# A change to a kernel

A Trainium2 kernel in Tile. Each change is traced through the code before it is run; then its result is given, and at the end why.

## The inputs

From the reference program:

~~~python
D_MODEL = 2048
BATCH = 1
SEQ = 256
DEPTH = 2
N_MIXERS = 2
N_MLSTM = (DEPTH + 1) // 2
N_GDN = DEPTH // 2
CHUNK = 64
EPS = 1e-6
ML_H = 4
ML_DV = D_MODEL // ML_H
ML_DQK = ML_DV // 2
GATE_SOFTCAP = 15.0
GK_H = 16
GV_H = 32
GD_K = 128
GD_V = 128
CONV_K = 4
MEM_LEN = 256
XA_H = 4
XA_DH = 128
D_FF = 4 * D_MODEL
ML_SPLITS = np.cumsum([ML_H * ML_DQK, ML_H * ML_DQK, ML_H * ML_DV, ML_H * ML_DV, ML_H]).tolist()
ML_IN = 2 * ML_H * ML_DQK + 2 * ML_H * ML_DV + 2 * ML_H
GDN_QKV = 2 * GK_H * GD_K + GV_H * GD_V
GDN_SPLITS = np.cumsum([GDN_QKV, GV_H * GD_V, GV_H]).tolist()
GDN_IN = GDN_QKV + GV_H * GD_V + 2 * GV_H
kernel_name = "hybrid_mlstm_gdn_memxattn_sandwich"
_drawn_inputs = setup_inputs
def setup_inputs(seed: int = 0) -> dict:
    key = jax.random.key(seed)
    ks = jax.random.split(key, 24)
    f32 = jnp.float32
    def nrm(k, shape, fan_in):
        return jax.random.normal(k, shape, f32) * (fan_in ** -0.5)
    def gain(k, shape):
        return 1.0 + 0.02 * jax.random.normal(k, shape, f32)
    dt = jnp.exp(jax.random.uniform(ks[20], (N_GDN, GV_H), f32) * (math.log(0.1) - math.log(0.001)) + math.log(0.001))
    return {
        "x": jax.random.normal(ks[0], (BATCH, SEQ, D_MODEL), f32),
        "mem": jax.random.normal(ks[1], (BATCH, MEM_LEN, D_MODEL), f32),
        "norm_g": gain(ks[2], (DEPTH, 6, D_MODEL)),
        "mem_norm_g": gain(ks[3], (D_MODEL,)),
        "w_mem_kv": nrm(ks[4], (D_MODEL, 2 * XA_H * XA_DH), D_MODEL),
        "w_xq": nrm(ks[5], (DEPTH, D_MODEL, XA_H * XA_DH), D_MODEL),
        "w_xo": nrm(ks[6], (DEPTH, XA_H * XA_DH, D_MODEL), XA_H * XA_DH),
        "w_up": nrm(ks[7], (DEPTH, D_MODEL, D_FF), D_MODEL),
        "w_down": nrm(ks[8], (DEPTH, D_FF, D_MODEL), D_FF),
        "mlstm_w_in": nrm(ks[9], (N_MLSTM, D_MODEL, ML_IN), D_MODEL),
        "mlstm_b_gates": jnp.concatenate([0.1 * jax.random.normal(ks[10], (N_MLSTM, ML_H), f32),
                                          3.0 + 3.0 * jax.random.uniform(ks[11], (N_MLSTM, ML_H), f32)], axis=-1),
        "mlstm_head_g": gain(ks[12], (N_MLSTM, ML_H * ML_DV)),
        "mlstm_w_out": nrm(ks[13], (N_MLSTM, ML_H * ML_DV, D_MODEL), ML_H * ML_DV),
        "gdn_w_in": nrm(ks[14], (N_GDN, D_MODEL, GDN_IN), D_MODEL),
        "gdn_conv_w": nrm(ks[15], (N_GDN, CONV_K, GDN_QKV), CONV_K),
        "gdn_a_log": jnp.log(jax.random.uniform(ks[16], (N_GDN, GV_H), f32, 1.0, 16.0)),
        "gdn_dt_bias": dt + jnp.log(-jnp.expm1(-dt)),
        "gdn_norm_g": gain(ks[17], (N_GDN, GD_V)),
        "gdn_w_out": nrm(ks[18], (N_GDN, GV_H * GD_V, D_MODEL), GV_H * GD_V),
    }
def setup_inputs(seed=0):
    import zlib
    import numpy as np
    out = dict(_drawn_inputs(seed))
    spreads = {}
    factors = {}
    for name, (base, spread) in spreads.items():
        noise = np.random.default_rng([zlib.crc32(name.encode()), seed]).standard_normal(out[name].shape)
        drawn = base * np.exp(spread * noise) if base else spread * noise
        out[name] = __import__('jax').numpy.asarray(drawn.astype(out[name].dtype))
    for name, factor in factors.items():
        out[name] = (out[name] * factor).astype(out[name].dtype)
    return out
~~~

## The kernel

This version passes the check below. Parts that the changes do not touch are left out, as marked.

~~~python
from contextlib import ExitStack
import concourse.bass as bass
from concourse import mybir
from concourse.masks import make_identity
from concourse._compat import with_exitstack
F32 = mybir.dt.float32
F32R = mybir.dt.float32r
AF = mybir.ActivationFunctionType
ALU = mybir.AluOpType
AX = mybir.AxisListType
PSUM = bass.MemoryType.PSUM
P = 128
T = 256
D = 2048
KB = D // P
UK = 4
UN = 512
EPS = 1e-6
ML_H, ML_DQK, ML_DV = 4, 256, 512
CAP = 15.0
GV_H, GK_H = 32, 16
GDN_QKV, GDN_Z = 8192, 4096
XA_H, XA_DH = 4, 128
D_FF = 8192
NQ = 4
FQ = D_FF // NQ
COL_MEM, COL_HEAD, COL_GDN, COL_CONV = 192, 208, 224, 256
SOLVE_FROM = 6
class Weights:
    def __init__(self, tc, ctx, ahead, bufs):
        self.nc = tc.nc
        self.raw = ctx.enter_context(tc.tile_pool(name="wraw", bufs=bufs[0]))
        self.hi = ctx.enter_context(tc.tile_pool(name="whi", bufs=bufs[1]))
        self.lo = ctx.enter_context(tc.tile_pool(name="wlo", bufs=bufs[2]))
        self.plan, self.ready, self.ahead, self.done, self.taken = [], [], ahead, 0, 0
    def add(self, key, w, k0, kn, n0, nn, tall=False):
        kk, un = (kn, P) if tall else (UK * P, UN)
        for n in range(n0, n0 + nn, un):
            w_n = min(un, n0 + nn - n)
            for k in range(k0, k0 + kn, kk):
                self.plan.append((key, w[k : min(k + kk, k0 + kn), n : n + w_n]))
    def begin(self, place=None):
        nc = self.nc
        if self.done == len(self.plan):
            return []
        key, src = self.plan[self.done]
        k, n = src.shape
        kb, i = k // P, self.done
        un = UN * UK // kb
        if place:
            hi, lo = zip(*(place(j) for j in range(kb)))
        else:
            ht = self.hi.tile([P, kb, un], F32R, tag="hi", name=f"hi{i}")
            lt = self.lo.tile([P, kb, un], F32R, tag="lo", name=f"lo{i}")
            hi, lo = ([t[:, j, :] for j in range(kb)] for t in (ht, lt))
        halves = []
        hb = kb // 2
        for k0 in range(0, kb, hb):
            raw = self.raw.tile([P, hb, un], F32, tag="raw", name=f"raw{i}_{k0}")
            nc.sync.dma_start(raw[:, :, :n], src[k0 * P : (k0 + hb) * P, :].rearrange("(kb p) n -> p kb n", p=P))
            def split(k0=k0, raw=raw):
                if kb == KB and n < P:
                    h_, l_ = ht[:, k0 : k0 + hb, 0:n], ht[:, k0 : k0 + hb, n : 2 * n]
                    a = nc.scalar.copy(h_, raw[:, :, :n])
                    return a, nc.vector.tensor_tensor(l_, raw[:, :, :n], h_, ALU.subtract)
                if place:
                    for j in range(hb):
                        h_ = hi[k0 + j][:, :n]
                        a = nc.scalar.copy(h_, raw[:, j, :n])
                        v = nc.vector.tensor_tensor(lo[k0 + j][:, :n], raw[:, j, :n], h_, ALU.subtract)
                    return a, v
                h_, l_ = ht[:, k0 : k0 + hb, :n], lt[:, k0 : k0 + hb, :n]
                a = nc.scalar.copy(h_, raw[:, :, :n])
                return a, nc.vector.tensor_tensor(l_, raw[:, :, :n], h_, ALU.subtract)
            halves.append(split)
        self.ready.append((key, hi, lo, kb, n))
        self.done += 1
        return halves
    def prefetch(self, n):
        while self.done < min(len(self.plan), self.taken + n):
            for half in self.begin():
                half()
    def take(self, key, ahead=None):
        self.prefetch(ahead or self.ahead)
        k, hi, lo, kb, n = self.ready[self.taken]
        assert k == key, (k, key)
        self.ready[self.taken] = None
        self.taken += 1
        return hi, lo, kb, n
@with_exitstack
def trunk(ctx: ExitStack, tc, x, mem, norm_g, mem_norm_g, w_mem_kv, w_xq, w_xo, w_up, w_down,
# ... lines 92 to 94 left out
    V, S, G, PE = nc.vector, nc.scalar, nc.gpsimd, nc.tensor
    const = ctx.enter_context(tc.tile_pool(name="const", bufs=1))
    ws = Weights(tc, ctx, ahead=2, bufs=(4, 2, 2))
    acts = ctx.enter_context(tc.tile_pool(name="acts", bufs=1))
    tmp = ctx.enter_context(tc.tile_pool(name="tmp", bufs=2))
    small = ctx.enter_context(tc.tile_pool(name="small", bufs=2))
    ps = ctx.enter_context(tc.tile_pool(name="ps", bufs=1, space=PSUM))
# ... lines 102 to 128 left out
    ident = const.tile([P, P], F32, name="ident")
    make_identity(nc, ident)
    ones = const.tile([P, P], F32, name="ones")
    G.memset(ones, 1.0)
    warm = const.tile([P, 1], F32, name="warm")
    eps_t = const.tile([P, 1], F32, name="eps_t")
    G.memset(eps_t, EPS)
    def mask(name, op, mult):
        m = const.tile([P, P], F32, name=name)
        G.memset(m, 1.0)
        G.affine_select(out=m, in_=m, compare_op=op, fill=0.0, base=0, pattern=[[mult, P]], channel_multiplier=-mult)
        return m
    tri_le, tri_lt, tri_gt = mask("tri_le", ALU.is_ge, 1), mask("tri_lt", ALU.is_gt, 1), mask("tri_gt", ALU.is_gt, -1)
    def behind(ins, *others):
        for o in others:
            tc.add_manual_dep(ins.ins, o.ins.name, mybir.DependencyInfo(
                mybir.DependencyClass.NoSync, mybir.DependencyReason.DATA), reason="issue order")
    cols = const.tile([P, 512], F32, name="cols")
    rows = acts.tile([P, 4, P], F32, tag="h15", name="rows")
# ... lines 148 to 150 left out
    bg = const.tile([P, 8], F32, name="bg")
# ... lines 152 to 157 left out
    def gain(l, s, kb):
        c = (l * 6 + s) * 16 + kb
        return cols[:, c : c + 1]
    def psum(name):
        return ps.tile([P, 512], F32, tag="ps", bufs=3, name=name)
    def acc(name):
        return ps.tile([P, 512], F32, tag="acc", bufs=5, name=name)
    def t256(name, bufs=4):
        return tmp.tile([P, T], F32, tag="t256", bufs=bufs, name=name)
# ... lines 167 to 179 left out
    class Rms:
        def __init__(self, name):
            self.ss, self.name = small.tile([P, 2, 4], F32, tag="ss" + name, name="ss" + name), name
        def add(self, src, t, c):
            junk = tmp.tile([P, 512], F32, tag="pair", bufs=3, name="junk")
            return S.activation(junk, src, AF.Square, accum_out=self.ss[:, t, c : c + 1])
        def sums(self):
            r = small.tile([P, 2], F32, tag="s" + self.name, name="s" + self.name)
            V.tensor_reduce(r, self.ss, AX.X, ALU.add)
            return r
        def rstd(self):
            r = self.sums()
            rsqrt(r, r, 1.0 / D, eps_t)
            return r
    def split_into(dst, src, scale=None):
        if scale is None:
            a = S.copy(dst[:, 0:T], src)
            return a, V.tensor_tensor(dst[:, T:], src, dst[:, 0:T], ALU.subtract)
        a = S.activation(dst[:, 0:T], src, AF.Copy, scale=scale)
        return a, V.scalar_tensor_tensor(dst[:, T:], src, scale, dst[:, 0:T], ALU.mult, ALU.subtract)
    def add_square(sums, src, first, eng):
        if first:
            S.activation(sums, src, AF.Square)
        else:
            sq = t256("sq")
            S.activation(sq, src, AF.Square)
            eng.tensor_tensor(sums, sums, sq, ALU.add)
    def token_sums(parts, name):
        p_ = psum(name)
        for i, s_ in enumerate(parts):
            for t in range(2):
                PE.matmul(p_[:, 2 * t : 2 * t + 2], s_[:, t * P : (t + 1) * P], ones[:, 0:2], start=(i == 0 and t == 0),
                          stop=(i == len(parts) - 1), skip_group_check=True)
        return p_[:, 0:4:2]
    def rsqrt(dst, src, scale, bias):
        S.activation(dst, src, AF.Sqrt, bias=bias, scale=scale)
        V.reciprocal(dst, dst)
    def spread(dst, col0, col1):
        for t, c in enumerate((col0, col1)):
            PE.matmul(dst[:, t * P : (t + 1) * P], c.to_broadcast([P, P]), ident, start=True, stop=True)
    class Bank:
        def __init__(self, t, wide):
            self.t, self.wide = t, wide
    def extra_unit(u0):
        while ws.done < ws.taken + 2:
            for half in ws.begin():
                half()
        def place(j):
            return [acts.tile([P, UN], F32R, tag=f"u{u0 + 4 * i + j}", name=f"xw{i}{j}") for i in range(2)]
        for half in ws.begin(place):
            half()
# ... lines 231 to 260 left out
    def prod_tall(key, srcs, n_fb, evac, before=None):
        for f in range(n_fb):
            if before:
                before(f)
            hi, lo, nk, n = ws.take(key)
            a = acc(f"{key}{f}")
            for k in range(nk):
                PE.matmul(a[:, 0:T], hi[k], srcs[k][:, 0:T], start=(k == 0), stop=False)
                PE.matmul(a[:, 0:T], hi[k], srcs[k][:, T:], start=False, stop=False)
                m = PE.matmul(a[:, 0:T], lo[k], srcs[k][:, 0:T], start=False, stop=(k == nk - 1))
            evac(f, Bank(a, False))
        return m
    def prod_few(key, srcs):
        hi, _, nk, n = ws.take(key)
        a = acc(key)
        for k in range(nk):
            PE.matmul(a[: 2 * n], hi[k][:, : 2 * n], srcs[k][:, :], start=(k == 0), stop=(k == nk - 1))
        d = join(Bank(a, True), key, 2 * n)
        two = small.tile([2 * n, n], F32, tag="two" + key, bufs=1, name="two" + key)
        V.tensor_tensor(two, ident[: 2 * n, 0:n], ident[: 2 * n, n : 2 * n], ALU.add)
        p_ = psum(key + "p")
        for t in range(2):
            PE.matmul(p_[:, t * n : (t + 1) * n], d[: 2 * n, t * P : (t + 1) * P], two, start=True, stop=True)
        return p_[:, 0 : 2 * n].rearrange("p (t n) -> p t n", t=2)
    def prod_tok(key, srcs, n_ch, evac, after=None, post=None, stagger=False):
# ... lines 286 to 327 left out
    xk = [const.tile([P, 2, 512], F32, name=f"xk{c}") for c in range(4)]
    def new_h(n=KB):
        return [acts.tile([P, 2 * T], F32R, tag=f"h{k}", name=f"h{k}") for k in range(n)]
    def new_u(n=KB):
        return [acts.tile([P, 2 * T], F32R, tag=f"u{k}", name=f"u{k}") for k in range(n)]
    def spread_sb(r, name):
        p_ = psum(name)
        spread(p_, r[:, 0:1], r[:, 1:2])
        b = acts.tile([P, T], F32, tag="rb", bufs=2, name="rb")
        S.copy(b, p_[:, 0:T])
        return b
    class Scales:
        def __init__(self, rstd, name):
            self.rstd, self.name, self.made = rstd, name, None
        def _make(self):
            if self.made is None:
                r = self.rstd()
                self.made = (r, spread_sb(r, self.name + "_rb"))
            return self.made
        tok = property(lambda self: self._make()[0])
        row = property(lambda self: self._make()[1])
    class Post:
        def __init__(self, l, s, bias=None):
            self.l, self.s, self.bias, self.halves, self.g, self.r, self.late = l, s, bias, [], {}, [], []
            self.y = [acts.tile([P, 2, 512], F32, tag=f"y{c}", name=f"y{c}") for c in range(4)]
            self.rms = Rms("post")
            for ch in range(2):
                self.load_gain(ch)
        def load_gain(self, ch):
            self.g[ch] = tmp.tile([P, 512], F32, tag="gain", name=f"g{ch}")
            src = norm_g[self.l : self.l + 1, self.s, ch * 512 : (ch + 1) * 512]
            nc.sync.dma_start(self.g[ch], src.to_broadcast([P, 512]))
        def add(self, ch, t, a, first):
            d = self.y[ch][:, t, :]
            return S.copy(d, a) if first else V.tensor_tensor(d, a, d, ALU.add)
# ... lines 363 to 386 left out
        def rstd(self, t):
            r = small.tile([P, 1], F32, tag=f"rpost{t}", name="rpost")
            V.tensor_reduce(r, self.rms.ss[:, t, :], AX.X, ALU.add)
            if self.bias is None:
                S.activation(r, r, AF.Sqrt, bias=eps_t, scale=1.0 / D)
            else:
                V.scalar_tensor_tensor(r, r, 1.0 / D, self.bias[:, t : t + 1], ALU.mult, ALU.add)
                S.sqrt(r, r)
            V.reciprocal(r, r)
            return r
        def residual(self, ch, t):
            x_ = xk[ch][:, t, :]
            return V.scalar_tensor_tensor(x_, self.y[ch][:, t, :], self.r[t], x_, ALU.mult, ALU.add)
    def advance(post, nxt):
# ... lines 401 to 406 left out
        for ch in range(4):
            if ch:
                behind(post.residual(ch, 1), hv)
            else:
                hv = post.residual(0, 1)
            if ch < 3:
                behind(post.residual(ch + 1, 0), hv)
            ha, hv = feed(xk[ch], ch, h, lambda k: gain(nxt[0], nxt[1], k))
            if ch == 0:
                for late in post.late:
# ... lines 417 to 419 left out
            if ch < 2:
                for half in halves:
                    a, v = half()
                    behind(a, ha)
                    behind(v, hv)
                halves = ws.begin() if ch == 0 else []
        return h, rms
    kmT = const.tile([P, XA_H, T], F32, name="kmT")
    vm = const.tile([P, 2, 512], F32, name="vm")
    mtok = [acts.tile([P, 2, 512], F32, tag=f"y{c}", name=f"mtok{c}") for c in range(4)]
    mrms, xrms = Rms("mem"), Rms("x")
    def load(dst, src, c):
        nc.sync.dma_start(dst[c], src[0, :, c * 512 : (c + 1) * 512].rearrange("(t p) d -> p t d", p=P))
    def squares(rms, tok, c, after):
        for t in range(2):
            behind(rms.add(tok[c][:, t, :], t, c), after)
    first = []
    for c in range(4):
        load(mtok, mem, c)
        first += ws.begin() if c < 2 else []
    nc.scalar.dma_start(rows[:, 2:4, :], cw.rearrange("(a r) p -> r a p", r=P))
    nc.scalar.dma_start(bg, mlstm_b_gates[0:1].to_broadcast([P, 8]))
    def columns(i0, i1):
        cps = psum("cps")
        for i in range(i0, i1):
            PE.transpose(cps[:, i * P : (i + 1) * P], rows[:, i, :], ident)
        V.tensor_copy(cols[:, i0 * P : i1 * P], cps[:, i0 * P : i1 * P])
    mh, h0 = new_u(), new_h(15)
    ends = []
    def mem_chunk(c):
        gains = lambda k: cols[:, COL_MEM + k : COL_MEM + k + 1]
        if c == 0:
            def weights_first(v):
                first[0]()
                behind(first[1]()[1], v)
# ... lines 455 to 466 left out
        if c == 3:
            load(xk, x, 0)
    prod_feat("k_m", mh, XA_H, lambda f, a: join(a, "km", dst=kmT[:, f, :]), before=mem_chunk)
    load(xk, x, 1)
    columns(0, 1)
    columns(2, 4)
    h0 += [acts.tile([P, 2 * T], F32R, tag="h15", name="h15")]
    def x_chunk(c):
        a = feed(xk[c], c, h0, lambda k: gain(0, 0, k))[0]
        if c < 2:
            load(xk, x, c + 2)
            squares(mrms, mtok, c + 2, a)
        else:
            squares(xrms, xk, c - 2, a)
    rm = []
    def ev_vm(c, t, a):
        if t == 0:
            rm.append(mrms.rstd())
        S.activation(vm[:, t, :], a, AF.Copy, scale=rm[0][:, t : t + 1])
    prod_tok("v_m", mh, 1, ev_vm, after=x_chunk)
    rm = rm[0]
    rm_b = spread_sb(rm, "msum_b")
    V.tensor_tensor(kmT, kmT, rm_b[:, None, :].to_broadcast([P, XA_H, T]), ALU.mult)
    todo = [(2, 0), (2, 1), (3, 0), (3, 1)]
    def x_rest(c):
        if todo:
            k, t = todo.pop(0)
            xrms.add(xk[k][:, t, :], t, k)
    def mlstm(sc, h, rms, before):
        rs = Scales(rms.rstd, "ml")
        qk = [acts.tile([P, 2, T], F32, tag=f"u{f}", name=f"qk{f}") for f in range(8)]
        def ev_q(f, a):
            d = join(a, "q")
            V.scalar_tensor_tensor(qk[f][:, 0, :], d, ML_DQK ** -0.5, rs.row, ALU.mult, ALU.mult)
        def ev_k(f, a):
            d = join(a, "k")
            V.tensor_tensor(qk[f][:, 1, :], d, rs.row, ALU.mult)
        prod_feat("q", h, 8, ev_q, before=before)
        prod_feat("k", h, 8, ev_k)
        gz = small.tile([P, 2, 8], F32, tag="gz", name="gz")
# ... lines 507 to 509 left out
        th = small.tile([P, 2, 8], F32, tag="gz2", name="th")
        S.activation(th, gz, AF.Tanh, scale=1.0 / CAP)
        ig, e, u, um, lf = (small.tile([P, 2, 4], F32, tag=f"mg{i}", name=f"mg{i}") for i in range(5))
# ... lines 513 to 521 left out
        for hd in range(ML_H):
            l0 = sc.tile([P, T], F32, tag="l0", name="l0")
            l1 = sc.tile([P, P], F32, tag="l1", name="l1")
# ... lines 525 to 532 left out
            dm = sc.tile([P, 3, P], F32, tag="dm", name="dm")
# ... lines 534 to 543 left out
            pm_ = sc.tile([P, 3, P], F32, tag="pm", bufs=4, name="pm")
# ... lines 545 to 552 left out
        rd = sc.tile([P, 8], F32, tag="rd", bufs=1, name="rd")
        nd = sc.tile([P, 8], F32, tag="nd", bufs=1, name="nd")
# ... lines 555 to 559 left out
        num = [acts.tile([P, 4, T], F32, tag=f"y{k}", name=f"num{k}") for k in range(4)]
        def head_out(hd):
            hs = sc.tile([P, T], F32, tag="hs", name="hs")
# ... lines 563 to 572 left out
            cb = sc.tile([P, 2], F32, tag="cb", name="cb")
# ... lines 574 to 584 left out
        def ev_v(c, t, a):
            if t == 0:
                vs[c] = sc.tile([P, 2, 512], F32, tag="v", name="v")
            S.activation(vs[c][:, t, :], a, AF.Copy, scale=rs.tok[:, t : t + 1])
            if t == 1:
                head_out(c)
        prod_tok("v", h, 4, ev_v)
        y = new_u()
        def ev_o(f, a):
            d = join(a, "o")
            V.tensor_tensor(d, d, rs.row, ALU.mult)
            S.activation(d, d, AF.Sigmoid)
            V.tensor_tensor(d, d, num[f // 4][:, f % 4, :], ALU.mult)
            split_into(y[f], d)
        prod_feat("o", h, KB, ev_o)
        return out_proj("m_out", y, 0, 1)
    def out_proj(key, y, l, s):
        post = Post(l, s)
        prod_tok(key, y, 4, post.take, post=post)
        return post
    def cross(sc, l, h, rms):
        rs = small.tile([P, 2], F32, tag="rs", name="rs")
        o = new_u(XA_H)
        prs = []
        def scales(c):
            if c == 3:
                rt = rms.rstd()
                V.tensor_scalar(rs, rt, XA_DH ** -0.5, None, ALU.mult)
                S.activation(warm, rt[:, 0:1], AF.Exp)
        def ev_q(f, a):
            qT = sc.tile([P, T], F32, tag="xq", name="xq")
            join(a, "xq", dst=qT)
            sp = psum("xs")
            for t in range(2):
                PE.matmul(sp[:, t * T : (t + 1) * T], qT[:, t * P : (t + 1) * P], kmT[:, f, :], start=True, stop=True)
            mx = small.tile([P, 2], F32, tag="mx", name="mx")
            V.tensor_reduce(mx, sp.rearrange("p (t m) -> p t m", t=2), AX.X, ALU.max)
            V.scalar_tensor_tensor(mx, mx, -1.0, rs, ALU.mult, ALU.mult)
            pr = sc.tile([P, 2, T], F32, tag="pr", bufs=4, name="pr")
            sm = small.tile([P, 2], F32, tag="sm", name="sm")
            for t in range(2):
                S.activation(pr[:, t, :], sp[:, t * T : (t + 1) * T], AF.Exp, bias=mx[:, t : t + 1],
                             scale=rs[:, t : t + 1], accum_out=sm[:, t : t + 1])
            V.reciprocal(sm, sm)
            for t in range(2):
                V.tensor_scalar(pr[:, t, :], pr[:, t, :], sm[:, t : t + 1], None, ALU.mult)
            prs.append(pr)
        prod_feat("xq", h, XA_H - 1, ev_q, wide=False, before=scales)
        def attend(f):
            tp = psum("xt")
            for m in range(2):
                for t in range(2):
                    PE.transpose(tp[:, m * T + t * P : m * T + (t + 1) * P], prs[f][:, t, m * P : (m + 1) * P], ident)
            prT = sc.tile([P, 2, T], F32, tag="prT", name="prT")
            V.tensor_copy(prT, tp.rearrange("p (m t) -> p m t", m=2))
            op = psum("xop")
            for m in range(2):
                PE.matmul(op[:, 0:T], vm[:, m, f * P : (f + 1) * P], prT[:, m, :], start=(m == 0), stop=(m == 1))
            split_into(o[f], op[:, 0:T])
        for f in range(XA_H - 1):
            attend(f)
        prod_tall("xq", h, 1, lambda f, a: ev_q(XA_H - 1, a))
        attend(XA_H - 1)
        return out_proj("xo", o, l, 3)
    def mlp_bias(rms):
        s2 = small.tile([P, 2], F32, tag="s2", name="s2")
        V.tensor_scalar(s2, rms.sums(), 1.0 / D, EPS, ALU.mult, ALU.add)
        V.scalar_tensor_tensor(s2, s2, EPS, s2, ALU.mult, ALU.mult)
        return s2
    def relu2(u):
        def ev_up(f, a):
            if a.wide:
                d = join(a, "up")
                V.scalar_tensor_tensor(d, d, 0.0, d, ALU.max, ALU.mult)
            else:
                d = t256("up")
                S.activation(d, a.t[:, 0:T], AF.Relu)
                V.scalar_tensor_tensor(d, a.t[:, 0:T], 0.0, d, ALU.max, ALU.mult)
            split_into(u[f], d)
        return ev_up
    def mlp(l, h, rms):
# ... lines 666 to 675 left out
        def last(ch, t, a):
            post.take(ch, t, a, True)
            if ch == 3:
                while post.late:
                    post.late.pop()()
                for i in range(4):
                    post.residual(i, t)
                    (nc.sync if i % 2 else nc.scalar).dma_start(out[0, t * P : (t + 1) * P, i * 512 : (i + 1) * 512],
                                                                xk[i][:, t, :])
        prod_tok("down", u, 4, last, stagger=True)
    def softplus(z, sc, n):
        a, e, u, m, r = (sc.tile([P, 2, n], F32, tag="sp_" + nm, name="sp_" + nm) for nm in "aeumr")
        V.tensor_scalar(a, z, -1.0, None, ALU.mult)
        V.tensor_tensor(a, a, z, ALU.max)
        S.activation(e, a, AF.Exp, scale=-1.0)
# ... lines 691 to 700 left out
    def gdn(g0, h, rms):
        at_d = tc.dram_tile([GV_H // 4, P, 6, 4, P], F32, name="at_d")
        a_d = tc.dram_tile([P, 2, 32, 32], F32, name="a_d")
        tn_d = tc.dram_tile([P, 64, 32], F32, name="tn_d")
        t_d = tc.dram_tile([P, 64, 64], F32, name="t_d")
        rk_d = tc.dram_tile([32, 2, P], F32, name="rk_d")
        v_d = tc.dram_tile([GV_H // 4, P, 2, 512], F32, name="v_d")
        rs = Scales(rms.rstd, "gd")
        nrk = g0.tile([P, 2, GK_H], F32, name="nrk")
        bq = g0.tile([P, 2, GK_H], F32, name="bq")
        def conv(ch, a, dst):
            pad = gp.tile([P, 3 + T], F32, tag="pad", bufs=4, name="pad")
            G.memset(pad[:, 0:3], 0.0)
            d = join(a, "cv")
            padded.append(V.tensor_tensor(pad[:, 3:], d, rs.row, ALU.mult))
            w = [cols[:, COL_CONV + j * 64 + ch : COL_CONV + j * 64 + ch + 1] for j in range(4)]
            c = t256("cv")
            S.activation(c, pad[:, 3:], AF.Copy, scale=w[3])
            for j in range(3):
                V.scalar_tensor_tensor(c, pad[:, j : j + T], w[j], c, ALU.mult, ALU.add)
            S.activation(dst, c, AF.Silu)
        vts, padded = {}, []
        def prod_v(c):
            vts[c] = [acts.tile([P, 2, T], F32, tag=f"u{c % 2 * 2 + i}", name=f"vT{c}_{i}") for i in range(2)]
            return prod_tall("gv", h, 4, lambda f, a: conv(32 + c * 4 + f, a, vts[c][f // 2][:, f % 2, :]))
        def store_v(c):
            for t in range(2):
                vp = psum("vp")
                for f in range(4):
                    PE.transpose(vp[:, f * P : (f + 1) * P], vts[c][f // 2][:, f % 2, t * P : (t + 1) * P], ident)
                o_ = acts.tile([P, 512], F32, tag=f"u{14 + t}", name=f"v4_{c}_{t}")
                S.copy(o_, vp)
                nc.gpsimd.dma_start(v_d[c, :, t, :], o_)
        gp_stack = ExitStack()
        gp = gp_stack.enter_context(tc.tile_pool(name="gp", bufs=1))
        with tc.tile_pool(name="gd1", bufs=1) as sc:
            tri_gt_r = sc.tile([P, P], F32R, name="tri_gt_r")
            V.tensor_copy(tri_gt_r, tri_gt)
            ones_r = sc.tile([P, P], F32R, name="ones_r")
            V.tensor_copy(ones_r, ones)
            dtb = sc.tile([P, 32], F32, name="dtb")
            nc.scalar.dma_start(dtb, gdn_dt_bias[0:1].to_broadcast([P, 32]))
            na = sc.tile([P, 32], F32, name="na")
            nc.scalar.dma_start(na, gdn_a_log[0:1].to_broadcast([P, 32]))
            tc.keep_in_program_order(S.activation(na, na, AF.Exp))
            z = sc.tile([P, 2, 64], F32, name="ab_z")
            def gates():
# ... lines 748 to 752 left out
                lnb = sc.tile([P, 2, 32], F32, name="lnb")
                V.tensor_scalar(lnb, z[:, :, 0:32], -1.0, None, ALU.mult)
                g = sc.tile([P, 2, 32], F32, name="g")
                for t in range(2):
                    V.scalar_tensor_tensor(g[:, t, :], z[:, t, 32:64], -1.0, na, ALU.mult, ALU.mult)
                gh = sc.tile([P, 2, 32], F32R, name="gh")
                V.tensor_copy(gh, g)
                gl = sc.tile([P, 2, 32], F32R, name="gl")
# ... lines 761 to 763 left out
                sufb = sc.tile([P, 32], F32, name="sufb")
                V.tensor_tensor(sufb, p_[:, 0:32], lnb[:, 0, :], ALU.add)
                return lnb, gh, gl, sufb
            def decays(grp):
                dm = [acts.tile([P, 2, 3, P], F32, tag=f"y{grp % 2 * 2 + i}", name="gdm") for i in range(2)]
                for blk, tt, lhs in ((0, 0, tri_gt_r), (1, 1, tri_gt_r), (2, 1, ones_r)):
                    ep = psum("gep")
                    if blk < 2:
                        rr = []
                        for i, src in enumerate((gh, gl)):
                            r_ = acts.tile([P, 4, P], F32R, tag=f"u{8 + 2 * tt + i}", name=f"gl{tt}{i}")
# ... lines 775 to 785 left out
            def prod_q(c):
                qks[c] = [acts.tile([P, 2, T], F32, tag=f"u{(c % 2) * 4 + i}", name=f"gqk{c * 4 + i}") for i in range(4)]
                ev = lambda f, a: conv(c * 4 + f, a, qks[c][f][:, 1, :])
                if c:
                    prod_tall("gq", h, 4, ev)
                else:
                    prod_feat("gq", h, 4, ev, wide=False)
            def prod_k(c):
                prod_tall("gk", h, 4, lambda f, a: conv(16 + c * 4 + f, a, qks[c][f][:, 0, :]))
            def norms(c):
                sp = psum("l2")
                for i in range(4):
                    sq = acts.tile([P, 2, T], F32, tag=f"u{12 + i % 2}", name="l2sq")
# ... lines 799 to 804 left out
                rk = sc.tile([P, 2, 4], F32, tag="rk", bufs=2, name="rk")
# ... lines 806 to 809 left out
            def pairs(grp):
                dm = decays(grp)
                at = g0.tile([P, 6, 4, P], F32, tag="at", name="at")
                for kh in range(2):
                    i = grp % 2 * 2 + kh
                    t_, rk = qks[grp // 2][i], rks[grp // 2]
                    gm = sc.tile([P, 2, 3, P], F32, tag="gm", bufs=2, name="gm")
# ... lines 817 to 852 left out
            store_v(0)
            p_ = psum("rkT")
            PE.transpose(p_[:32, 0:P], nrk.rearrange("p t h -> p (t h)"), ident)
            rkt = sc.tile([32, P], F32, name="rkt")
            V.tensor_scalar(rkt, p_[:32, 0:P], -1.0, None, ALU.mult)
            for v2 in range(2):
                nc.gpsimd.dma_start(rk_d[:, v2, :], rkt)
        with tc.tile_pool(name="gd2", bufs=1) as sc:
            def solve():
                rki = sc.tile([P, 2, 1, 32], F32, name="rki")
                nc.gpsimd.dma_start(rki, rk_d.rearrange("r v (c i) -> (r v c) i", c=2))
                tm = sc.tile([P, 64, 64], F32, name="tm")
                clear = G.memset(tm, 0.0)
                G.memset(tm.rearrange("p c i -> p (c i)")[:, 0:4096:65], 1.0)
                work = g0.tile([P, 2560], F32, tag="at", name="solve_w")
                am = work[:, 0:2048].rearrange("p (s j i) -> p s j i", s=2, j=32)
                pv = work[:, 2048:].rearrange("p (s c) -> p s c", s=2)
                zero = acts.tile([P, 32, 32], F32, tag="y1", name="zero")
                G.memset(zero, 0.0)
                nc.gpsimd.dma_start(tn_d[:, 32:, :], zero)
                d_ = nc.gpsimd.dma_start(work[:, 0:2048], a_d.rearrange("p s j i -> p (s j i)"))
                behind(clear, d_)
                after = yield
                behind(V.tensor_tensor(am, am, rki.to_broadcast([P, 2, 32, 32]), ALU.mult), after)
                tv = tm.rearrange("p (s c) i -> p s c i", s=2)
                td = [tv[:, 0, :, 0:32], tv[:, 1, :, 32:64]]
                t4 = bass.AP(td[0].tensor, td[0].offset, [list(td[0].ap[0]), [32 * 64 + 32, 2], [64, 32], [1, 32]])
                for s in range(31):
                    n, w = 31 - s, s + 1
                    p_ = pv[:, :, 0 : w * n].rearrange("p s (c i) -> p s c i", i=n)
                    m = V.tensor_tensor(p_, t4[:, :, 0:w, s : s + 1].to_broadcast([P, 2, w, n]),
                                        am[:, :, s : s + 1, s + 1 :].to_broadcast([P, 2, w, n]), ALU.mult)
                    behind(m, after)
                    V.tensor_tensor(t4[:, :, 0:w, s + 1 :], t4[:, :, 0:w, s + 1 :], p_, ALU.subtract)
                    after = yield
                nc.gpsimd.dma_start(t_d, tm)
                tn = acts.tile([P, 32, 32], F32, tag="y0", name="tn")
                S.copy(tn, td[0].rearrange("p c i -> p i c"))
                nc.gpsimd.dma_start(tn_d[:, 0:32, :], tn)
# ... lines 892 to 903 left out
        with tc.tile_pool(name="gd3", bufs=1) as sc:
            post = Post(1, 1)
            def core(grp, zs, ys):
                vt = sc.tile([P, 2, 512], F32, tag="vt", bufs=2, name="vt")
                nc.gpsimd.dma_start(vt, v_d[grp])
                ti = sc.tile([P, 2, 4, 64], F32, tag="ti", bufs=2, name="ti")
                for tt in range(2):
                    base = (tt * GV_H + grp * 4) * 2
                    nc.gpsimd.dma_start(ti[:, tt], t_d[base : base + 8].rearrange("(g c) j i -> (c j) g i", c=2))
                ab = g0.tile([P, 6, 4, P], F32, tag="at", name="ab")
                nc.gpsimd.dma_start(ab, at_d[grp])
                aa, aq = ab[:, 0:3], ab[:, 3:6]
                w = vt
                tn = sc.tile([P, 2, 4, 32], F32, tag="tn", name="tn")
                for tt in range(2):
                    base = (tt * GV_H + grp * 4) * 2
                    nc.gpsimd.dma_start(tn[:, tt], tn_d[base : base + 8].rearrange("(g c) i j -> (c i) g j", c=2))
                np_ = psum("np")
                for tt in range(2):
                    for c2 in range(2):
                        r_ = slice(c2 * 64, c2 * 64 + 64)
                        for hh in range(4):
                            c = (tt * 4 + hh) * 32
                            PE.matmul(np_[r_, c : c + 32], aa[r_, tt, hh, r_], tn[r_, tt, hh, :],
                                      start=(tt == 0 and hh == 0), stop=(tt == 1 and hh == 3), skip_group_check=True)
                V.tensor_tensor(tn.rearrange("p t (k v) i -> p t k (v i)", k=2),
                                np_[:, 0:T].rearrange("p (t k i) -> p t k i", t=2, k=2),
                                nrk[:, :, grp * 2 : grp * 2 + 2].unsqueeze(3).to_broadcast([P, 2, 2, 64]), ALU.mult)
                xp = psum("xp")
                for tt in range(2):
                    for c2 in range(2):
                        r1, r2 = slice(c2 * 64, c2 * 64 + 32), slice(c2 * 64 + 32, c2 * 64 + 64)
                        for hh in range(4):
                            c = (tt * 4 + hh) * 32
                            PE.matmul(xp[r1, c : c + 32], tn[r2, tt, hh, :], ti[r2, tt, hh, 32:64],
                                      start=(tt == 0 and hh == 0), stop=(tt == 1 and hh == 3), skip_group_check=True)
                for c2 in range(2):
                    r1 = slice(c2 * 64, c2 * 64 + 32)
                    S.copy(ti[r1, :, :, 32:64], xp[r1, 0:T].rearrange("p (t h i) -> p t h i", t=2, h=4))
                def minus(r_, tt, cp):
                    for kh in range(2):
                        s_ = slice(kh * T, kh * T + T)
                        hk = grp * 2 + kh
                        V.scalar_tensor_tensor(vt[r_, tt, s_], cp[r_, s_], nrk[r_, tt, hk : hk + 1], vt[r_, tt, s_],
                                               ALU.mult, ALU.add)
                for tt in range(2):
                    if tt == 1:
                        cp = psum("cp")
                        for hh in range(4):
                            PE.matmul(cp[:, hh * P : (hh + 1) * P], aa[:, 2, hh, :], w[:, 0, hh * P : (hh + 1) * P],
                                      start=(hh == 0), stop=(hh == 3), skip_group_check=True)
                        minus(slice(0, P), 1, cp)
                    for c2 in range(2):
                        r_ = slice(c2 * 64, c2 * 64 + 64)
                        if c2 == 1:
                            cp = psum("cp")
                            for hh in range(4):
                                PE.matmul(cp[64:128, hh * P : (hh + 1) * P], aa[0:64, tt, hh, 64:128],
                                          w[0:64, tt, hh * P : (hh + 1) * P], start=(hh == 0), stop=(hh == 3),
                                          skip_group_check=True)
                            minus(r_, tt, cp)
                        wp = psum("wp")
                        for hh in range(4):
                            PE.matmul(wp[r_, hh * P : (hh + 1) * P], ti[r_, tt, hh, :],
                                      vt[r_, tt, hh * P : (hh + 1) * P], start=(hh == 0), stop=(hh == 3),
                                      skip_group_check=True)
                        S.copy(w[r_, tt, :], wp[r_])
                ops = []
                ss = sc.tile([P, 2, 4], F32, tag="ss", bufs=2, name="ss")
                for tt in range(2):
                    op = psum("op")
                    for hh in range(4):
                        for st in range(tt + 1):
                            PE.matmul(op[:, hh * P : (hh + 1) * P], aq[:, 1 if st else tt * 2, hh, :],
                                      w[:, st, hh * P : (hh + 1) * P], start=(hh == 0 and st == 0),
                                      stop=(hh == 3 and st == tt), skip_group_check=True)
                    sq = tmp.tile([P, 4, P], F32, tag="pair", bufs=3, name="osq")
                    S.activation(sq, op.rearrange("p (h e) -> p h e", h=4), AF.Square)
                    V.tensor_reduce(ss[:, tt, :], sq, AX.X, ALU.add)
                    ops.append(op)
                for tt in range(2):
                    sv = ss[:, tt, :].rearrange("p (k v) -> p k v", k=2)
                    V.scalar_tensor_tensor(sv, sv, 1.0 / 128, bq[:, tt, grp * 2 : grp * 2 + 2].unsqueeze(2).to_broadcast(
                        [P, 2, 2]), ALU.mult, ALU.add)
                S.sqrt(ss, ss)
                V.reciprocal(ss, ss)
                for tt in range(2):
                    for hh in range(4):
                        s_ = slice(hh * P, (hh + 1) * P)
                        V.scalar_tensor_tensor(zs[:, tt, s_], ops[tt][:, s_], ss[:, tt, hh : hh + 1], zs[:, tt, s_],
# ... lines 994 to 1002 left out
            for half in range(2):
                y = new_u()
                for g4 in range(4):
                    zs = sc.tile([P, 2, 512], F32, tag="zs", bufs=2, name="zs")
# ... lines 1007 to 1014 left out
    for l in range(2):
        if l == 0:
            with tc.tile_pool(name="ml", bufs=2) as sc:
                post = mlstm(sc, h, xrms, x_rest)
        else:
            with tc.tile_pool(name="g0", bufs=1) as g0:
                post = gdn(g0, h, xs)
        h, xs = advance(post, (l, 2))
        with tc.tile_pool(name="xa", bufs=2) as sc:
# ... lines 1024 to 1030 left out
_INS = ["x", "mem", "norm_g", "mem_norm_g", "w_mem_kv", "w_xq", "w_xo", "w_up", "w_down", "mlstm_w_in",
        "mlstm_b_gates", "mlstm_head_g", "mlstm_w_out", "gdn_w_in", "gdn_conv_w", "gdn_a_log", "gdn_dt_bias",
        "gdn_norm_g", "gdn_w_out"]
def kernel(**inputs):
# ... lines 1035 to 1040 left out
    for name in _INS:
        a = np.ascontiguousarray(inputs[name])
        arrays[f"in_{name}"] = a
        args.append(nc.dram_tensor(f"in_{name}", a.shape, mybir.dt.from_np(a.dtype), kind="ExternalInput").ap())
    args.append(nc.dram_tensor("out_x", inputs["x"].shape, F32, kind="ExternalOutput").ap())
# ... lines 1046 to 1050 left out
~~~

## The check

Each version is built for the chip and then run in the instruction-level simulator with its race detector on. The run must end, and the outputs must be finite and agree with the reference within bounds. A version can fail by a data race, a semaphore race, a deadlock, NaN or inf, wrong values, a read of memory that it has not written, or a refusal by the build. The simulator fills memory that was never written with NaN and refuses most reads of bytes that still belong to an earlier tile. Tile gives a tile its slot at its first write; tiles of one tag take their slots in the order in which the code first writes them, while other ready work may be reordered; a deadlock over slots is found when the kernel is built. The race detector takes semaphore waits and drains, with what follows from them, as order. Queue order serves between TensorE's matmuls and transposes, except in the row-tile case below; on another engine it does not order a compute instruction's write after an earlier compute instruction's read, whatever the distance. It also counts as data races, when nothing orders them, two engines on one PSUM bank and 32-partition quadrant, reads included; two matmuls from different row tiles of one tiling mode into one bank and quadrant; and two Pool instructions in which different Q7 cores both read or both write the same 16 partitions, the cores being counted from each operand's start partition. A wait on an engine's compute instruction covers its earlier compute instructions. Most reads of SBUF or PSUM bytes last written under another tensor's name are refused, padding included.

## Change 1, to the kernel above

~~~diff
--- before.py
+++ after.py
@@ -424,8 +424,12 @@
                     behind(v, hv)
                 halves = ws.begin() if ch == 0 else []
         return h, rms
-    kmT = const.tile([P, XA_H, T], F32, name="kmT")
-    vm = const.tile([P, 2, 512], F32, name="vm")
+    km_d = tc.dram_tile([P, XA_H * T], F32, name="km_d")
+    vm_d = tc.dram_tile([P, 2 * 512], F32, name="vm_d")
+    kv_stack = ExitStack()
+    kv = kv_stack.enter_context(tc.tile_pool(name="kv", bufs=1))
+    kmT = kv.tile([P, XA_H, T], F32, name="kmT")
+    vm = kv.tile([P, 2, 512], F32, name="vm")
     mtok = [acts.tile([P, 2, 512], F32, tag=f"y{c}", name=f"mtok{c}") for c in range(4)]
     mrms, xrms = Rms("mem"), Rms("x")
     def load(dst, src, c):
@@ -487,6 +491,9 @@
     rm = rm[0]
     rm_b = spread_sb(rm, "msum_b")
     V.tensor_tensor(kmT, kmT, rm_b[:, None, :].to_broadcast([P, XA_H, T]), ALU.mult)
+    nc.gpsimd.dma_start(km_d, kmT.rearrange("p h m -> p (h m)"))
+    nc.gpsimd.dma_start(vm_d, vm.rearrange("p m d -> p (m d)"))
+    kv_stack.close()
     todo = [(2, 0), (2, 1), (3, 0), (3, 1)]
     def x_rest(c):
         if todo:
@@ -605,6 +612,10 @@
     def cross(sc, l, h, rms):
         rs = small.tile([P, 2], F32, tag="rs", name="rs")
         o = new_u(XA_H)
+        kmT = sc.tile([P, XA_H, T], F32, bufs=1, name="kmT")
+        nc.gpsimd.dma_start(kmT.rearrange("p h m -> p (h m)"), km_d)
+        vm = sc.tile([P, 2, 512], F32, bufs=1, name="vm")
+        nc.gpsimd.dma_start(vm.rearrange("p m d -> p (m d)"), vm_d)
         prs = []
         def scales(c):
             if c == 3:
@@ -701,7 +712,7 @@
     def gdn(g0, h, rms):
         at_d = tc.dram_tile([GV_H // 4, P, 6, 4, P], F32, name="at_d")
         a_d = tc.dram_tile([P, 2, 32, 32], F32, name="a_d")
-        tn_d = tc.dram_tile([P, 64, 32], F32, name="tn_d")
+        tn_d = tc.dram_tile([P, 64, 64], F32, name="tn_d")
         t_d = tc.dram_tile([P, 64, 64], F32, name="t_d")
         rk_d = tc.dram_tile([32, 2, P], F32, name="rk_d")
         v_d = tc.dram_tile([GV_H // 4, P, 2, 512], F32, name="v_d")
@@ -867,9 +878,10 @@
                 work = g0.tile([P, 2560], F32, tag="at", name="solve_w")
                 am = work[:, 0:2048].rearrange("p (s j i) -> p s j i", s=2, j=32)
                 pv = work[:, 2048:].rearrange("p (s c) -> p s c", s=2)
-                zero = acts.tile([P, 32, 32], F32, tag="y1", name="zero")
+                tn = [acts.tile([P, 32, 32], F32, tag=f"y{i}", name="tn") for i in range(2)]
+                zero = acts.tile([P, 32, 32], F32, tag="y2", name="zero")
                 G.memset(zero, 0.0)
-                nc.gpsimd.dma_start(tn_d[:, 32:, :], zero)
+                nc.gpsimd.dma_start(tn_d[:, 0:32, 32:], zero)
                 d_ = nc.gpsimd.dma_start(work[:, 0:2048], a_d.rearrange("p s j i -> p (s j i)"))
                 behind(clear, d_)
                 after = yield
@@ -886,9 +898,10 @@
                     V.tensor_tensor(t4[:, :, 0:w, s + 1 :], t4[:, :, 0:w, s + 1 :], p_, ALU.subtract)
                     after = yield
                 nc.gpsimd.dma_start(t_d, tm)
-                tn = acts.tile([P, 32, 32], F32, tag="y0", name="tn")
-                S.copy(tn, td[0].rearrange("p c i -> p i c"))
-                nc.gpsimd.dma_start(tn_d[:, 0:32, :], tn)
+                for i in range(2):
+                    S.copy(tn[i], td[i].rearrange("p c i -> p i c"))
+                    r_ = slice(i * 32, i * 32 + 32)
+                    nc.gpsimd.dma_start(tn_d[:, r_, r_], tn[i])
             solver, steps = solve(), {3: 12, 4: 8, 5: 6, 6: 6}
             next(solver)
             for c in range(2, 8):
@@ -903,71 +916,89 @@
         gp_stack.close()
         with tc.tile_pool(name="gd3", bufs=1) as sc:
             post = Post(1, 1)
+            tfs = [sc.tile([P, 2, 4, P], F32, name=f"tf{i}") for i in range(2)]
+            for tf in tfs:
+                G.memset(tf[64:, :, :, 0:64], 0.0)
             def core(grp, zs, ys):
                 vt = sc.tile([P, 2, 512], F32, tag="vt", bufs=2, name="vt")
                 nc.gpsimd.dma_start(vt, v_d[grp])
-                ti = sc.tile([P, 2, 4, 64], F32, tag="ti", bufs=2, name="ti")
+                tf = tfs[grp % 2]
+                tn = sc.tile([P, 2, 4, 64], F32, tag="tn", bufs=2, name="tn")
+                half = [slice(c2 * 64, c2 * 64 + 64) for c2 in range(2)]
                 for tt in range(2):
                     base = (tt * GV_H + grp * 4) * 2
-                    nc.gpsimd.dma_start(ti[:, tt], t_d[base : base + 8].rearrange("(g c) j i -> (c j) g i", c=2))
+                    for c2 in range(2):
+                        r_ = half[c2]
+                        nc.gpsimd.dma_start(tf[r_, tt, :, r_],
+                                            t_d[base : base + 8].rearrange("(g c) j i -> c j g i", c=2)[c2])
+                        n_ = slice(c2 * 64, c2 * 64 + (32 if c2 else 64))
+                        nc.gpsimd.dma_start(tn[n_, tt, :, 0 : n_.stop - n_.start], tn_d[base : base + 8].rearrange(
+                            "(g c) i j -> c i g j", c=2)[c2][0 : n_.stop - n_.start, :, 0 : n_.stop - n_.start])
                 ab = g0.tile([P, 6, 4, P], F32, tag="at", name="ab")
                 nc.gpsimd.dma_start(ab, at_d[grp])
                 aa, aq = ab[:, 0:3], ab[:, 3:6]
                 w = vt
-                tn = sc.tile([P, 2, 4, 32], F32, tag="tn", name="tn")
-                for tt in range(2):
-                    base = (tt * GV_H + grp * 4) * 2
-                    nc.gpsimd.dma_start(tn[:, tt], tn_d[base : base + 8].rearrange("(g c) i j -> (c i) g j", c=2))
+                q1 = [slice(c2 * 64, c2 * 64 + 32) for c2 in range(2)]
+                q2 = [slice(c2 * 64 + 32, c2 * 64 + 64) for c2 in range(2)]
                 np_ = psum("np")
                 for tt in range(2):
-                    for c2 in range(2):
-                        r_ = slice(c2 * 64, c2 * 64 + 64)
-                        for hh in range(4):
+                    for hh in range(4):
+                        for c2 in range(2):
                             c = (tt * 4 + hh) * 32
-                            PE.matmul(np_[r_, c : c + 32], aa[r_, tt, hh, r_], tn[r_, tt, hh, :],
+                            PE.matmul(np_[q2[c2], c : c + 32], aa[q1[c2], tt, hh, q2[c2]], tn[q1[c2], tt, hh, 0:32],
                                       start=(tt == 0 and hh == 0), stop=(tt == 1 and hh == 3), skip_group_check=True)
-                V.tensor_tensor(tn.rearrange("p t (k v) i -> p t k (v i)", k=2),
-                                np_[:, 0:T].rearrange("p (t k i) -> p t k i", t=2, k=2),
-                                nrk[:, :, grp * 2 : grp * 2 + 2].unsqueeze(3).to_broadcast([P, 2, 2, 64]), ALU.mult)
+                na_ = t256("na")
+                for c2 in range(2):
+                    V.tensor_tensor(na_[q2[c2]].rearrange("p (t k i) -> p t k i", t=2, k=2),
+                                    np_[q2[c2], 0:T].rearrange("p (t k i) -> p t k i", t=2, k=2),
+                                    nrk[q2[c2], :, grp * 2 : grp * 2 + 2].unsqueeze(3).to_broadcast([32, 2, 2, 64]),
+                                    ALU.mult)
                 xp = psum("xp")
                 for tt in range(2):
-                    for c2 in range(2):
-                        r1, r2 = slice(c2 * 64, c2 * 64 + 32), slice(c2 * 64 + 32, c2 * 64 + 64)
-                        for hh in range(4):
-                            c = (tt * 4 + hh) * 32
-                            PE.matmul(xp[r1, c : c + 32], tn[r2, tt, hh, :], ti[r2, tt, hh, 32:64],
-                                      start=(tt == 0 and hh == 0), stop=(tt == 1 and hh == 3), skip_group_check=True)
+                    for hh in range(4):
+                        c = (tt * 4 + hh) * 32
+                        at_end = dict(start=(tt == 0 and hh == 0), stop=(tt == 1 and hh == 3), skip_group_check=True)
+                        for c2 in range(2):
+                            t2 = tf[q2[c2], tt, hh, q2[c2]]
+                            PE.matmul(xp[q1[c2], c : c + 32], na_[q2[c2], c : c + 32], t2, **at_end)
+                        PE.matmul(xp[q2[0], c : c + 32], tf[q2[0], tt, hh, q2[0]], na_[q2[0], c : c + 32], **at_end)
+                x4 = lambda r_: xp[r_, 0:T].rearrange("p (t h i) -> p t h i", t=2, h=4)
+                V.tensor_copy(tn[q2[0], :, :, 0:32], x4(q2[0]))
                 for c2 in range(2):
-                    r1 = slice(c2 * 64, c2 * 64 + 32)
-                    S.copy(ti[r1, :, :, 32:64], xp[r1, 0:T].rearrange("p (t h i) -> p t h i", t=2, h=4))
-                def minus(r_, tt, cp):
-                    for kh in range(2):
-                        s_ = slice(kh * T, kh * T + T)
-                        hk = grp * 2 + kh
-                        V.scalar_tensor_tensor(vt[r_, tt, s_], cp[r_, s_], nrk[r_, tt, hk : hk + 1], vt[r_, tt, s_],
-                                               ALU.mult, ALU.add)
+                    S.copy(tf[q1[c2], :, :, q2[c2]], x4(q1[c2]))
+                np_ = psum("np")
+                xp = psum("xp")
+                for tt in range(2):
+                    for hh in range(4):
+                        c = (tt * 4 + hh) * 64
+                        PE.matmul(np_[half[1], c : c + 64], aa[half[0], tt, hh, half[1]], tn[half[0], tt, hh, :],
+                                  start=(tt == 0 and hh == 0), stop=(tt == 1 and hh == 3), skip_group_check=True)
+                na_ = tmp.tile([P, 512], F32, tag="pair", bufs=3, name="na")
+                V.tensor_tensor(na_[half[1]].rearrange("p (t k i) -> p t k i", t=2, k=2),
+                                np_[half[1]].rearrange("p (t k i) -> p t k i", t=2, k=2),
+                                nrk[half[1], :, grp * 2 : grp * 2 + 2].unsqueeze(3).to_broadcast([64, 2, 2, P]), ALU.mult)
+                for tt in range(2):
+                    for hh in range(4):
+                        c = (tt * 4 + hh) * 64
+                        PE.matmul(xp[half[0], c : c + 64], na_[half[1], c : c + 64], tf[half[1], tt, hh, half[1]],
+                                  start=(tt == 0 and hh == 0), stop=(tt == 1 and hh == 3), skip_group_check=True)
+                S.copy(tf[half[0], :, :, half[1]], xp[half[0]].rearrange("p (t h i) -> p t h i", t=2, h=4))
                 for tt in range(2):
                     if tt == 1:
                         cp = psum("cp")
                         for hh in range(4):
                             PE.matmul(cp[:, hh * P : (hh + 1) * P], aa[:, 2, hh, :], w[:, 0, hh * P : (hh + 1) * P],
                                       start=(hh == 0), stop=(hh == 3), skip_group_check=True)
-                        minus(slice(0, P), 1, cp)
-                    for c2 in range(2):
-                        r_ = slice(c2 * 64, c2 * 64 + 64)
-                        if c2 == 1:
-                            cp = psum("cp")
-                            for hh in range(4):
-                                PE.matmul(cp[64:128, hh * P : (hh + 1) * P], aa[0:64, tt, hh, 64:128],
-                                          w[0:64, tt, hh * P : (hh + 1) * P], start=(hh == 0), stop=(hh == 3),
-                                          skip_group_check=True)
-                            minus(r_, tt, cp)
-                        wp = psum("wp")
-                        for hh in range(4):
-                            PE.matmul(wp[r_, hh * P : (hh + 1) * P], ti[r_, tt, hh, :],
-                                      vt[r_, tt, hh * P : (hh + 1) * P], start=(hh == 0), stop=(hh == 3),
-                                      skip_group_check=True)
-                        S.copy(w[r_, tt, :], wp[r_])
+                        for kh in range(2):
+                            s_ = slice(kh * T, kh * T + T)
+                            hk = grp * 2 + kh
+                            V.scalar_tensor_tensor(vt[:, 1, s_], cp[:, s_], nrk[:, 1, hk : hk + 1], vt[:, 1, s_],
+                                                   ALU.mult, ALU.add)
+                    wp = psum("wp")
+                    for hh in range(4):
+                        PE.matmul(wp[:, hh * P : (hh + 1) * P], tf[:, tt, hh, :], vt[:, tt, hh * P : (hh + 1) * P],
+                                  start=(hh == 0), stop=(hh == 3), skip_group_check=True)
+                    S.copy(w[:, tt, :], wp)
                 ops = []
                 ss = sc.tile([P, 2, 4], F32, tag="ss", bufs=2, name="ss")
                 for tt in range(2):
~~~

### Trace

1. Hunks in order.
- `kmT`, `vm` move from `const` to a pool `kv`; DRAM tiles `km_d`, `vm_d` are new.
- Both are stored by GpSimd DMA after the `rm_b` scaling; `kv_stack.close()`.
- `cross` reloads them into `sc` tiles, 4 KiB each per partition.
- `tn_d` widens to [P, 64, 64].
- `solve`: `tn` becomes two tiles (tags y0, y1), `zero` moves to y2 and goes to `tn_d[:, 0:32, 32:]`.
- The two `tn[i]` are stored on the diagonal blocks of `tn_d`.
- gd3: two tiles `tf0`, `tf1` [P,2,4,128], `tn` [P,2,4,64] with bufs=2, `ti` removed; new matmuls into `np_` and `xp` (tag ps) on 32- and 64-partition slices; `na_` from tags t256 and pair; `wp` now contracts over 128 partitions.

2. `kmT`/`vm` round trip. `kmT` is written by `join(..., dst=kmT[:, f, :])` for f = 0..3 and scaled before the store; `vm[:, t, :]` is written for t = 0, 1 in `ev_vm`. In `cross` the names are local, loaded whole (1024 floats each) before `ev_q` and `attend` close over them. Tile orders store before load through the DRAM tile. `kv` opens and closes with no other printed pool opened between; `feed`, `prod_feat` and `prod_tok` are partly left out. Space: 8 KiB leaves `const`; gd3 gains 8 KiB of `tf` and 3 KiB of `tn`, loses 4 KiB of `ti`, net about even.

3. Tags in `solve`. `tn[0]`, `tn[1]` get slots at `S.copy`, after the 31 steps; `zero` is first written by `G.memset(zero, 0.0)` and released after its DMA. Each is 4 KiB, within the y tag size of [P,2,512] floats. The earlier holders of y0..y2 are the `decays` tiles, read in `pairs`, which is partly left out.

4. Is unwritten `tn_d` read? Written blocks: [0:32, 0:32] from `tn[0]`, [32:64, 32:64] from `tn[1]`, [0:32, 32:64] from `zero`. Block [32:64, 0:32] is never written. For c2 = 0, `n_ = slice(0, 64)` and the source is `[c2][0:64, :, 0:64]`: rows i = 32..63, columns j = 0..31 of the even rows of `tn_d` are included. So the DMA copies never-written DRAM bytes into `tn[32:64, tt, :, 0:32]`. For c2 = 1, `n_ = slice(64, 96)`, source [0:32, :, 0:32], all written. The copied block is replaced by `V.tensor_copy(tn[q2[0], :, :, 0:32], x4(q2[0]))` before its only compute reader, the matmul on `tn[half[0], tt, hh, :]`; the first `np_` matmuls read `tn[q1[c2], ..., 0:32]` only. NaN therefore does not spread, yet the read of unwritten DRAM itself takes place at grp = 0, tt = 0, before any matmul of `core`. Whether a DMA that merely moves such bytes is refused, the Trainium skill does not say.

5. `tf` coverage. Diagonal blocks `tf[r_, tt, :, r_]` come from `t_d`, written whole from `tm`. `tf[64:, :, :, 0:64]` is zeroed once per tile and never rewritten. `tf[half[0], :, :, half[1]]` is written by the last `S.copy` before `wp` reads `tf[:, tt, hh, :]`. Reuse at grp + 2 is a write after read on one tile, tracked by Tile. All 128 × 128 entries have a writer.

6. First `np_` loop, row and column tiles. The order is now tt, hh, then c2 innermost. Trip (0,0,0): output partitions 32..63, operands at partitions 0..31, so row tile 0, quadrant 1. Trip (0,0,1): output 96..127, operands at 64..95, row tile 64, quadrant 3. Trip (1,3,1): c = 224, columns 224..255. Each quadrant is fed by one row tile only. `start` is set on the first matmul of each quadrant; it clears bits only in that quadrant, and later matmuls overwrite disjoint columns. `na_[q2[c2]]` reads exactly those quadrants, columns 0..255, one PSUM input and `nrk` on matching partitions. Whether the builder accepts a start partition of 96 is not shown; the Trainium skill, "TensorE: Matmul & The Clock Gate", lists 0/32/64/96 as tile positions, and the passing code used row start 96 (`r2` for c2 = 1).

7. First `xp` loop. Three matmuls per (tt, hh): output quadrant 0 from row tile 32 (`na_[q2[0]]`); quadrant 2 from row tile 96; quadrant 1 from row tile 32 (`tf[q2[0], tt, hh, q2[0]]`). Again one row tile per quadrant, so the row-tile rule of the check is not met. Contraction is 32 and M is 32 in all three.

8. Readers of that `xp` bank. `V.tensor_copy(... x4(q2[0]))` reads quadrant 1 on VectorE; `S.copy(... x4(q1[c2]))` reads quadrants 0 and 2 on ScalarE. The Trainium skill, "PSUM — Partial Sum Buffer", says different quadrants of one bank run clean together, and Tile also serialises same-bank pairs of two engines within a tensor. All three quadrants were written over columns 0..255.

9. Second level. `np_[half[1], c : c + 64]`, c = 0..448, fills 512 columns from row tile 0; `xp[half[0]]` from row tile 64. `xp` takes its slot at first write, after `na_`. With ps bufs=3 the readers of each of these two tiles precede the next ps tile's first write, so no slot cycle arises here. A recycled bank is written only after the earlier readers, which waited on the earlier matmuls. The `na_` pair tile is read only on partitions 64..127, which are written.

10. Arithmetic. `tm[p, c, i]` holds T transposed, so `tf[j, i] = T[i, j]`; `tn[i, j] = T[i, j]`. Level one: `np_ = A21·T11`, scaled by the negative `nrk` per row; `xp[q1] = na_ᵀ·tf22 = (T22·na_)ᵀ`, the transposed T21 block for `tf[q1, q2]`. The third matmul gives `tf22ᵀ·na_ = T22·na_ = T21`, the untransposed block for `tn[32:64, 0:32]`. `tn[0:64]` is then the full lower-triangular T of half 0: T11, zero, T21, T22. Level two repeats the formula at size 64, using `tf[half[1], ..., half[1]]` after its `S.copy`. The head-to-k broadcast splits 512 columns as t=2, k=2, 128 = two heads of 64. `w = tfᵀ·v` equals the old two-step substitution. In-place `S.copy(w[:, tt, :], wp)` follows all four matmuls that read `vt[:, tt]`.

11. Removed `minus` for half tiles: its waits ordered `wp` after the VectorE update; now `wp` for tt = 1 reads `vt[:, 1]` after the `scalar_tensor_tensor` writes, a tracked dependency.

12. Weighing. Values, slots and PSUM use hold. The one certain irregularity is the load of `tn_d[.., 32:64, 0:32]`, never written, on every schedule. By the stated behaviour, never-written memory is filled with NaN, and the refusal concerns bytes under another tensor's name; a fresh DRAM tile has no earlier owner in the printed lines. The NaN lands in `tn[32:64, :, :, 0:32]` and is closed by `V.tensor_copy(tn[q2[0], :, :, 0:32], x4(q2[0]))` before any engine reads it. The forecast is a pass, with that DMA as the riskiest access; a refusal of it would be the first failure.

Verdict before the run: it passes the check (chance of passing: 52 in 100).

### Result

The version produced NaN or inf.

~~~text
NonfiniteError: tn_d_10420 has 4096 nan elements, 25%
~~~

## Trying a fix

Step 4 names it: the `c2 == 0` load moves 4 × 64 × 64 = 16384 elements of `tn_d`; the unwritten lower-left blocks are 4 × 32 × 32 = 4096, the message's 25%. They need a writer; `zero` already has the shape, and one store serves every group.

~~~diff
--- before.py
+++ after.py
@@ -883,4 +883,5 @@
                 G.memset(zero, 0.0)
                 nc.gpsimd.dma_start(tn_d[:, 0:32, 32:], zero)
+                nc.gpsimd.dma_start(tn_d[:, 32:, 0:32], zero)
                 d_ = nc.gpsimd.dma_start(work[:, 0:2048], a_d.rearrange("p s j i -> p (s j i)"))
                 behind(clear, d_)
~~~

Two `zero` stores and two `tn[i]` stores now cover all four 32 × 32 blocks, so the load meets no NaN. `V.tensor_copy` still puts the real block over the zeros. No space is added; `zero` merely has one more reader before its slot is released. The remaining risk is a second fault in `core`, whose matmuls this run may not have reached: bank use and arithmetic recount cleanly, so a pass is likely. Chance of passing: 84 in 100.

The patched version passed the check.

The run confirms that the load no longer meets NaN and that no second failure shows; the patched version was not run on a chip. The patch only quiets the check: computed values stay the same, and it keeps the whole change and adds one store. "They need a writer" is too strong: splitting the `c2 == 0` load, so that it skips those blocks, would also do.

## Why change 1 failed

The deciding rule comes from the message: NaN in the bytes that a DMA reads stops the run, whatever follows. In the passing kernel both halves of the [P, 64, 32] `tn_d` were written, by `tn` and by `zero`.

By the code only the checker objects: `V.tensor_copy(tn[q2[0], :, :, 0:32], x4(q2[0]))` replaces those bytes before the matmul on `tn[half[0], tt, hh, :]` reads them (chip not run).

The trace in hindsight. Step 4 found the fault exactly: "the DMA copies never-written DRAM bytes into `tn[32:64, tt, :, 0:32]`". Step 12 then wrongly forecast a pass, on the ground that the NaN "is closed by `V.tensor_copy(tn[q2[0], :, :, 0:32], x4(q2[0]))` before any engine reads it".

That assumed, unchecked, that NaN counts only when a compute engine reads it or it reaches an output. Step 4 had left the point open and looked for the answer in the skill, although the check itself has a rule. The overwrite protects the values in `tn`; it does not undo the read of `tn_d` that comes before it.

The printed check lists both NaN and a read of memory that the version has not written as failures, and fills such memory with NaN. Step 12 took up the fill and the refusal of "bytes under another tensor's name", but passed over the clause on a read of memory that the version has not written. A read certain on every schedule should therefore have ranked as a failure. The patched version's pass bears out the values argued in steps 5 and 10.

To carry over. When a change alters which parts of a tile are written or which parts a DMA reads, list the writers block by block against the range read. Count an unwritten part that a DMA reads as a failure in the simulator at that read, even if the destination is overwritten before use.
